# Transformer layer with differential attention, latent attention and gated output

A Trainium2 kernel in Tile, and a series of changes to it. Each change is traced through the code, then its result is given.

A prologue normalises and modulates the input into `hTh` and `hTl`, and `projections` multiplies them by weights split into high and low parts, spilling queries, keys and values to DRAM tiles. `mixing` then walks 32 steps, 16 of differential attention and 16 of latent attention, each covering 256 query columns of one head. TensorE forms scores, transposes and products in PSUM, ScalarE takes exponentials, and VectorE and GpSimd do the elementwise work. Between the steps 16 calls of `gate` write the halves of eight gate heads to `sg_d`; `diff_norm` reads heads 0 to 3 and `load_sg` reads heads 4 to 7. Dependencies recorded on each tile, DRAM tiles included, and a limited number of slots per tag order the engines and the transfers.

## The inputs

The reference program's inputs, by name, type and shape:

~~~text
x: float32 [1, 1024, 1024]
c: float32 [1, 1024]
positions: int32 [1, 1024]
rel_bias: float32 [32, 4]
ada_w: float32 [1, 1024, 3072]
ada_b: float32 [1, 3072]
norm_g: float32 [1, 1024]
w_in: float32 [1, 1024, 3008]
diff_q_norm: float32 [1, 64]
diff_k_norm: float32 [1, 64]
diff_lambda: float32 [1, 4, 64]
diff_sub_norm: float32 [1, 128]
mla_q_a_norm: float32 [1, 256]
mla_kv_a_norm: float32 [1, 128]
w_uq: float32 [1, 256, 768]
w_uk: float32 [1, 128, 512]
w_uv: float32 [1, 128, 512]
mla_q_norm: float32 [1, 192]
mla_k_norm: float32 [1, 192]
w_out: float32 [1, 1024, 1024]
~~~

## The kernel

This version passes the check below. Parts that the changes do not touch are left out, as marked.

~~~python
import math
from contextlib import ExitStack
import concourse.bass as bass
import concourse.tile as tile
from concourse import mybir
from concourse.masks import make_identity
F32 = mybir.dt.float32
F32R = mybir.dt.float32r
I32 = mybir.dt.int32
AF = mybir.ActivationFunctionType
ALU = mybir.AluOpType
AX = mybir.AxisListType
PSUM = bass.MemoryType.PSUM
DRAM = bass.MemoryType.DRAM
P = 128
S = 1024
D = 1024
NT = S // P
KT = D // P
EPS = 1e-6
BIG = 2.0 ** 100
MAGIC = 12582912.0
THRESH = (1, 2, 3, 4, 5, 6, 7, 8, 12, 16, 23, 32, 46, 64, 91)
LAM_INIT = 0.8 - 0.6 * math.exp(-0.3 * 0)
CQ, CKV = 256, 128
COL_DQ, COL_DK, COL_DV, COL_MLA, COL_G = 0, 512, 1024, 1536, 1984
INV_2PI_LIMBS = 6
W1 = 7
MID = 4
BANKS = {"a": 2, "b": 3, "c": 2, "t": 1}
GMIN = -88.0
FIRST = "acactc"
FILL = (1, 1, 1, 1, 1, 1, 1, 1, 1, 1, 0, 0)
STAGES = {"st": 2, "mst": 3}
EVAC = 300
WRAW = 5
W_LONG, W_ALL = 3, 8
PARTIAL = 2
ORDER = (12, 13, 14, 16, 15, 17, 18, 19)
M0_LOAD = 10
BIAS_AT = 4
BIAS_BUFS = 2
GAINS = 4
class Fused:
    def __init__(self, ctx, tc, ins, out, general, tagname, flag=None):
        self.flag = flag
        self.ctx, self.tc, self.nc = ctx, tc, tc.nc
        self.i, self.out = ins, out
        self.general = general
        self.pre = tagname
    def pool(self, ctx, name, bufs=1, **kw):
        return ctx.enter_context(self.tc.tile_pool(name=self.pre + name, bufs=bufs, **kw))
    def mm3(self, out, wh, wl, xh, xl, start, stop):
        t = self.nc.tensor
        t.matmul(out, wh, xh, start=start, stop=False)
        t.matmul(out, wh, xl, start=False, stop=False)
        t.matmul(out, wl, xh, start=False, stop=stop)
    def rstd(self, out, ss, scale, pool, tag="rs"):
        a, v = self.nc.scalar.activation, self.nc.vector
        n = out.shape[1]
        x = pool.tile([P, 8], F32, name="rsx", tag=f"{tag}vx", bufs=6)[:, :n]
        t = pool.tile([P, 8], F32, name="rst", tag=f"{tag}vt", bufs=6)[:, :n]
# ... lines 63 to 71 left out
    def act_tables(self):
        self.tc.keep_in_program_order(self.nc.scalar.preload_act_table_set("natural_log_exp_and_others"))
    def constants(self):
        nc, i = self.nc, self.i
        c = self.c = self.pool(self.ctx, "const")
        self.eps_t = c.tile([P, 1], F32, name="eps_t")
        nc.vector.memset(self.eps_t, EPS)
        self.ident_r, self.ones_r = (c.tile([P, P], F32R, name=n) for n in ("ident_r", "ones_r"))
        self.ident, self.ones = (t.bitcast(F32) for t in (self.ident_r, self.ones_r))
    def load_rows(self, d, rows, srcs):
        r = 0
        for src in srcs:
            m = src.shape[1] // P
            d(rows[r : r + m], src.rearrange("o (k p) -> (o k) p", p=P))
            r += m
    def columns(self, out, rows):
        n = rows.shape[0]
        t = self.bank("t", "cols")
        self.nc.tensor.transpose(t[:, 0:n], rows, self.ident[0:n, 0:n])
        self.nc.vector.tensor_copy(out, t[:, 0:n])
    def scratch(self, tag):
        return self.tmp.tile([P, 512], F32, name="scr", tag=tag, bufs=STAGES[tag])
# ... lines 94 to 102 left out
    def gain_products(self):
        nc, c, t = self.nc, self.c, self.gains
        v = nc.vector
        self.gd = c.tile([P, 64], F32, name="gd")
        self.gm = c.tile([P, 64], F32, name="gm")
        cols = c.tile([P, 6], F32, name="cols2")
        self.mqa, self.mkva, self.gsub, self.gmc = cols[:, 0:2], cols[:, 2:3], cols[:, 3:4], cols[:, 4:5]
        self.nlam = c.tile([P, 1], F32, name="nlam")
# ... lines 111 to 126 left out
    def rope_tables(self):
        nc, i, c = self.nc, self.i, self.c
        v = nc.vector
        self.cc = self.tmp.tile([P, NT, 64], F32, name="cc")
        self.sc = self.tmp.tile([P, NT, 64], F32, name="sc")
# ... lines 132 to 145 left out
        def reduce_turns(t):
            v.tensor_scalar(n, t, MAGIC, None, op0=ALU.add)
            v.tensor_scalar(n, n, -MAGIC, None, op0=ALU.add)
            v.tensor_tensor(t, t, n, op=ALU.subtract)
# ... lines 150 to 188 left out
        def series(out, first, last):
            v.tensor_scalar(out, y, (-1.0) ** (last // 2) / math.factorial(last), None, op0=ALU.mult)
            for d in range(last - 2, first, -2):
                stt(out, out, (-1.0) ** (d // 2) / math.factorial(d), y, op0=ALU.add, op1=ALU.mult)
# ... lines 193 to 201 left out
    def prologue(self):
# ... lines 203 to 208 left out
        self.sg_d = spill.tile([8, P, S], F32, name="sg_d")
        self.gate_d = spill.tile([1, D], F32, name="gate_d")
        self.vec_d = spill.tile([2, 4, 512], F32, name="vec_d")
        self.bias_d = spill.tile([2, 4, P, 256], F32, name="bias_d")
        self.md_d = spill.tile([2, 4, P, S], F32, name="md_d")
        self.dk_d, self.dq_d = (spill.tile([8, P, S], F32, name=f"d{n}_d") for n in "kq")
        self.mkp_d, self.mqp_d = (spill.tile([4, P, S], F32, name=f"mp{n}_d") for n in "kq")
        self.mk_d, self.mq_d = (spill.tile([4, P, S], F32, name=f"m{n}_d") for n in "kq")
        self.dv_d, self.mv_d = (spill.tile([4, P, NT, P], F32, name=f"{n}v_d") for n in "dm")
        hp = self.pool(self.hctx, "h")
        xp = self.pool(xctx, "x", side="right")
        ident = xp.tile([P, P], F32, name="ident")
# ... lines 221 to 223 left out
        self.hTh = hp.tile([P, KT, S], F32R, name="hTh")
        xT = [[hp.tile([P, 512], F32, name="xTk", tag="hl", bufs=2 * KT) for _ in range(KT)] for _ in range(2)]
# ... lines 226 to 236 left out
        def load_x(s):
            xt = xp.tile([P, D], F32, name="xt", tag="xt", bufs=NT)
            nc.sync.dma_start(xt, x[:, s, :])
            xs.append(xt)
        def load_ada(k):
            t = xp.tile([P, KT, 2, P], F32, name="ada", tag="ada", bufs=4)
            for h in range(2):
                js = slice(4 * h, 4 * h + 4)
                for g in range(2):
                    nc.sync.dma_start(t[:, js, g, :], ada[:, js, g, k * P : k * P + P])
            adas.append(t)
        self.pctx = ExitStack()
        pt = self.pt = self.pool(self.pctx, "ps0", space=PSUM)
        cols = c.tile([P, 24], F32, name="cols")
        rows = [xp.tile([n, P], F32, name=f"rows{n}") for n in (KT, 3 * KT)]
# ... lines 252 to 254 left out
        sc = self.silu_c = c.tile([P, KT], F32, name="silu_c")
        scz = xp.tile([P, KT, 32], F32, name="scz")
        v.memset(scz, 0.0)
        def silu_columns():
            c_col = c.tile([P, KT], F32, name="c_col")
# ... lines 260 to 265 left out
        ss = c.tile([P, NT], F32, name="ssx")
        rs = c.tile([P, NT], F32, name="rsx")
        self.ab = c.tile([P, KT, 2], F32, name="ab_mod")
        gs = {}
        def gemv(k):
            t = pt.tile([P, 512], F32, name="gv", tag="t", bufs=1)
            for j in range(KT):
                r = slice(32 * (j % 4), 32 * (j % 4) + 32)
                nc.tensor.matmul(t[r, 0:256], scz[:, j], adas[k][:, j].rearrange("p h n -> p (h n)"), start=j < 4, stop=j >= 4)
            gs[k] = xp.tile([P, 2, P], F32, name="gemv", tag="gemv", bufs=2)
            a.copy(gs[k].rearrange("p h n -> p (h n)"), t[:, 0:256])
        def modulation(k):
            g = gs.pop(k)
            m = pt.tile([P, 512], F32, name="mod", tag="t", bufs=1)
# ... lines 280 to 285 left out
        def squares(s):
            if s % 2:
                v.tensor_tensor_reduce(
                    out=junk[1], in0=xs[s], in1=xs[s], scale=1.0, scalar=0.0, op0=ALU.mult, op1=ALU.add, accum_out=ss[:, s : s + 1]
                )
            else:
                a.activation(junk[0], xs[s], AF.Square, accum_out=ss[:, s : s + 1])
        def inverse(s, n=2):
            self.rstd(rs[:, s : s + n], ss[:, s : s + n], 1.0 / D, c)
            for j in range(s, s + n):
                v.tensor_scalar(rows_r[:, j % 4], self.ones, rs[:, j : j + 1], None, op0=ALU.mult)
        def spread(b, tag):
            t = bank_for(tag)
            for j in range(4):
                nc.tensor.transpose(t[:, j * P : j * P + P], rows_r[:, j], self.ident)
            v.tensor_copy(rbc[b], t)
        def bank_for(tag):
            return pt.tile([P, 512], F32, name="xT", tag=tag, bufs=BANKS[tag])
        def transposed(b, j, k, t):
            nc.tensor.transpose(t[:, j * P : j * P + P], xs[4 * b + j][:, k * P : k * P + P], self.ident)
        def copied(b, k, t, act=False):
            if act:
                a.copy(xT[b][k], t)
            else:
                v.tensor_copy(xT[b][k], t)
        def modulated(b, k, src=None):
            h32 = xp.tile([P, 512], F32, name="h32", tag="h32", bufs=3)
            sl = slice(512 * b, 512 * b + 512)
            scale, shift = self.ab[:, k, 0:1], self.ab[:, k, 1:2]
            v.scalar_tensor_tensor(h32, xT[b][k] if src is None else src, scale, rbc[b], op0=ALU.mult, op1=ALU.mult)
            a.activation(self.hTh[:, k, sl], h32, AF.Identity, bias=shift)
            self.hTl[b].append(hp.tile([P, 512], F32R, name="hTl", tag="hl", bufs=2 * KT))
            v.scalar_tensor_tensor(self.hTl[b][k], h32, shift, self.hTh[:, k, sl].bitcast(F32), op0=ALU.add, op1=ALU.subtract)
        acc = {}
        def step(k, tiles, between={}):
            n = unit[2]
            hi, lo = unit[0][k], unit[1][k]
            for m, s in enumerate(tiles):
                if m in between:
                    between[m]()
                if k == 0:
                    tag = "aaccbbb"[s]
                    acc[s] = pt.tile([P, 512], F32, name="u1", tag=tag, bufs=BANKS[tag])
                x = self.hTh[:, k, s * P : s * P + P]
                nc.tensor.matmul(acc[s][:, :n], x, hi, start=k == 0, stop=False)
                nc.tensor.matmul(acc[s][:, :n], x, lo, start=False, stop=False)
            for m, s in enumerate(tiles):
                if m + len(tiles) in between:
                    between[m + len(tiles)]()
# ... lines 335 to 337 left out
        def load(k):
            load_ada(k)
            raws[k] = self.fetch_rows(COL_MLA, k, 448)
# ... lines 341 to 347 left out
        E = mybir.EngineType
        junk = [xp.tile([P, D], F32, name="junk", tag=f"junk{x}") for x in range(2)]
        rows_r = xp.tile([P, 4, P], F32, name="rows_r")
        rbc = [xp.tile([P, 512], F32, name=f"rbc{b}") for b in range(2)]
        split = lambda k: self.split_rows(unit, raws.pop(k), True)
        with self.tc.manual_schedule(engines={E.PE, E.DVE, E.Activation, E.Pool}):
            banks = [bank_for(t) for t in "aaccbb"]
            def turned(b, j, ks):
                for k in ks:
                    transposed(b, j, k, banks[k])
# ... lines 358 to 444 left out
    def bank(self, tag, name):
        return self.pt.tile([P, 512], F32, name=name, tag=tag, bufs=BANKS[tag])
    def fetch_rows(self, col, k, n):
        w = self.i["w_in"][0].rearrange("(k p) n -> p k n", p=P)
        raw = self.wp.tile([P, 512], F32, name="wraw", tag="wraw", bufs=WRAW)[:, :n]
        self.nc.sync.dma_start(raw, w[:, k, col : col + n])
        return raw
    def weight_pair(self):
        pool, bufs = (self.wp, W_LONG) if self.wn % W_ALL < W_LONG else (self.w2, W_ALL - W_LONG)
        self.wn += 1
        return [pool.tile([P, 512], F32R, name=f"w{x}", tag=f"w{x}", bufs=bufs) for x in "hl"]
    def split_rows(self, unit, raw, pool):
        nc = self.nc
        hi, lo, n = unit
        h, l = (t[:, :n] for t in self.weight_pair())
        nc.scalar.copy(h, raw)
        (nc.gpsimd if pool else nc.vector).tensor_tensor(l, raw, h.bitcast(F32), op=ALU.subtract)
        hi.append(h)
        lo.append(l)
    def load_unit(self, col, n):
        unit = [], [], n
        for k in range(KT):
            self.split_rows(unit, self.fetch_rows(col, k, n), k % 2)
        return unit
    def unit_mm(self, acc, s, k, unit):
        hi, lo, n = unit
        sl = slice(s * P, s * P + P)
        self.mm3(acc[:, :n], self.hTh[:, k, sl], self.hTl[s // 4][k][:, (s % 4) * P : (s % 4) * P + P], hi[k][:, :n], lo[k][:, :n], k == 0, k == KT - 1)
    def evac_qk(self, ps, s, dst, gain):
        nc, v, tmp = self.nc, self.nc.vector, self.tmp
        sq = tmp.tile([P, 512], F32, name="sq", tag="sq", bufs=2)
        nc.scalar.activation(sq, ps, AF.Square)
        ss = tmp.tile([P, 8], F32, name="ss", tag="ss", bufs=6)
        v.tensor_reduce(ss, sq.rearrange("p (g n) -> p g n", g=8), axis=AX.X, op=ALU.add)
        r = tmp.tile([P, 8], F32, name="r", tag="r", bufs=6)
        self.rstd(r, ss, 1.0 / 64, tmp)
        x = tmp.tile([P, 8, 64], F32, name="xn", tag="xn", bufs=2)
# ... lines 482 to 484 left out
        xx = tmp.tile([P, 8, 2, 64], F32R, name="xx", tag="xx", bufs=2)
        nc.scalar.copy(xx[:, :, 0], x)
        v.tensor_tensor(xx[:, :, 1], x, xx[:, :, 0].bitcast(F32), op=ALU.subtract)
        def transpose():
            for b in range(2):
                t = self.pt.tile([P, 4, P], F32R, name="kt", tag="t", bufs=1)
                for j in range(4):
                    nc.tensor.transpose(t[:, j, :], xx[:, 4 * b + j].rearrange("p x n -> p (x n)"), self.ident_r)
                self.spill(dst, 4 * b, s, t, a=b == 0)
        return transpose
    def spill(self, dst, h0, s, t, a=True, scale=None, tag="st"):
        nc = self.nc
        st = self.tmp.tile([P, 4, P], F32, name="st", tag=tag, bufs=STAGES[tag])
        src = t.bitcast(F32)
        if scale is not None:
            nc.scalar.activation(st, src, AF.Identity, scale=scale)
        elif a:
            nc.scalar.copy(st, src)
        else:
            nc.vector.tensor_copy(st, src)
        (nc.scalar if a or scale is not None else nc.sync).dma_start(dst[h0 : h0 + 4].rearrange("h p t -> p h t")[:, :, s * P : s * P + P], st)
    def evac_v(self, t, s, dst, a):
        st = self.tmp.tile([P, 512], F32, name="vst", tag="vst", bufs=2)
        if a:
            self.nc.scalar.copy(st, t)
        else:
            self.nc.vector.tensor_copy(st, t)
        (self.nc.scalar if a else self.nc.sync).dma_start(dst.rearrange("h p s n -> p h s n")[:, :, s, :], st.rearrange("p (h n) -> p h n", h=4))
    def mla_evac(self, t, s):
        lat = self.lat[s] = self.tmp.tile([P, 448], F32, name="lat", tag="lat", bufs=NT)
        if s % 2 == 0:
            self.nc.scalar.copy(lat, t[:, 0:448])
        else:
            self.nc.vector.tensor_copy(lat, t[:, 0:448])
    def mla_latent(self, s):
        v, a, tmp, lat = self.nc.vector, self.nc.scalar, self.tmp, self.lat[s]
        sq = tmp.tile([P, 512], F32, name="sq", tag="sq", bufs=2)
        ss = tmp.tile([P, 8], F32, name="ss", tag="ss", bufs=6)
        r = tmp.tile([P, 8], F32, name="r", tag="r", bufs=6)
# ... lines 524 to 529 left out
    def mla_weights(self):
        nc, v, a, i, tmp = self.nc, self.nc.vector, self.nc.scalar, self.i, self.tmp
        def load(src, n, g, nm):
            hi = tmp.tile([P, n], F32R, name=f"{nm}h")
            lo = tmp.tile([P, n], F32R, name=f"{nm}l")
            w = n if n <= 512 else n // 2
            for c0 in range(0, n, w):
                sl = slice(c0, c0 + w)
                raw = self.wp.tile([P, 512], F32, name="wraw", tag="wraw", bufs=WRAW)[:, :w]
                nc.sync.dma_start(raw, src[:, sl])
                a.activation(hi[:, sl], raw, AF.Identity, scale=g)
                v.scalar_tensor_tensor(lo[:, sl], raw, g, hi[:, sl].bitcast(F32), op0=ALU.mult, op1=ALU.subtract)
            return hi, lo
        uq = i["w_uq"][0].rearrange("(k p) n -> p k n", p=P)
# ... lines 544 to 546 left out
    def rope(self, out, src, nh, s):
        g = self.nc.gpsimd
        t = self.tmp.tile([P, 4, 64], F32, name="rt", tag="rt", bufs=1)[:, :nh, :]
        bc = lambda x: x.unsqueeze(1).to_broadcast([P, nh, x.shape[-1]])
        g.tensor_tensor(t[:, :, 0:32], src[:, :, 32:64], bc(self.sc[:, s, 0:32]), op=ALU.mult)
        g.tensor_tensor(t[:, :, 32:64], src[:, :, 0:32], bc(self.sc[:, s, 32:64]), op=ALU.mult)
        g.tensor_tensor(out, src, bc(self.cc[:, s, :]), op=ALU.mult)
        g.tensor_tensor(out, out, t, op=ALU.add)
    def split(self, hi, lo, src):
        g = self.nc.gpsimd
        g.tensor_scalar(hi, src, 1.0, 0.0, op0=ALU.mult, op1=ALU.add)
        g.tensor_tensor(lo, src, hi.bitcast(F32), op=ALU.subtract)
    def mla_tile(self, s):
        nc, v, a, tmp, pt = self.nc, self.nc.vector, self.nc.scalar, self.tmp, self.pt
        lat = self.lat.pop(s)
        kpe = tmp.tile([P, 1, 64], F32, name="kpe", tag="kpe", bufs=1)
        self.rope(kpe, lat[:, 384:448].unsqueeze(1), 1, s)
        kps = tmp.tile([P, 1], F32, name="kps", tag="kps", bufs=4)
        sq = tmp.tile([P, 512], F32, name="sq", tag="msq", bufs=2)
        a.activation(sq[:, 0:64], kpe[:, 0, :], AF.Square, accum_out=kps)
        nc.gpsimd.tensor_tensor(kpe[:, 0, :], kpe[:, 0, :], self.gm, op=ALU.mult)
        t = pt.tile([P, 3, P], F32, name="ct", tag="b", bufs=3)
        for j in range(3):
            nc.tensor.transpose(t[:, j, :], lat[:, j * P : j * P + P], self.ident)
        ch = tmp.tile([P, 3, P], F32R, name="ch", tag="ch", bufs=1)
        cl = tmp.tile([P, 3, P], F32R, name="cl", tag="cl", bufs=1)
        a.copy(ch, t)
        v.tensor_tensor(cl, t, ch.bitcast(F32), op=ALU.subtract)
        yield
        kn = pt.tile([P, 4, P], F32, name="kn", tag="b", bufs=3)
        self.mm3(kn.rearrange("p h n -> p (h n)"), ch[:, 2], cl[:, 2], *self.wk, True, True)
        ksq = tmp.tile([P, 4, P], F32, name="ksq", tag="msq", bufs=2)
        a.activation(ksq, kn, AF.Square)
        kss = tmp.tile([P, 4], F32, name="kss", tag="kss", bufs=4)
        v.tensor_reduce(kss, ksq, axis=AX.X, op=ALU.add)
        v.tensor_scalar(kss, kss, kps[:, 0:1], None, op0=ALU.add)
        kr = tmp.tile([P, 4], F32, name="krs", tag="krs", bufs=4)
        self.rstd(kr, kss, 1.0 / 192, tmp, "mrs")
        kf = tmp.tile([P, 4, P], F32, name="kf", tag="kf", bufs=1)
        v.tensor_tensor(kf, kn, kr.unsqueeze(2).to_broadcast([P, 4, P]), op=ALU.mult)
        kp = tmp.tile([P, 4, 64], F32, name="kp", tag="kp", bufs=1)
# ... lines 588 to 590 left out
        kk = tmp.tile([P, 4, 2, 64], F32R, name="kk", tag="kk", bufs=1)
        self.split(kk[:, :, 0], kk[:, :, 1], kp)
        vv = pt.tile([P, 512], F32, name="vv", tag="b", bufs=3)
        self.mm3(vv, ch[:, 2], cl[:, 2], *self.wv, True, True)
        self.evac_v(vv, s, self.mv_d, True)
        qn = tmp.tile([P, 4, P], F32, name="qn", tag="qn", bufs=1)
        qp = tmp.tile([P, 4, 64], F32, name="qp", tag="qp", bufs=1)
        for b in range(2):
            qq = pt.tile([P, 2, 192], F32, name="qu", tag="b", bufs=3)
# ... lines 600 to 603 left out
            qsq = tmp.tile([P, 2, 192], F32, name="qsq", tag="msq", bufs=2)
            a.activation(qsq, qq, AF.Square)
            qss = tmp.tile([P, 2], F32, name="qss", tag="qss", bufs=4)
            v.tensor_reduce(qss, qsq, axis=AX.X, op=ALU.add)
            qr = tmp.tile([P, 2], F32, name="qrs", tag="qrs", bufs=4)
# ... lines 609 to 613 left out
        qk = tmp.tile([P, 4, 2, 64], F32R, name="qk", tag="qk", bufs=1)
        self.split(qk[:, :, 0], qk[:, :, 1], qp)
        yield
        for dst, src, gain in ((self.mk_d, kf, self.gmc[:, 0:1]), (self.mq_d, qn, None)):
            t = pt.tile([P, 4, P], F32, name="kqt", tag="b", bufs=3)
            for h in range(4):
                nc.tensor.transpose(t[:, h, :], src[:, h, :], self.ident)
            self.spill(dst, 0, s, t, scale=gain, tag="mst")
        yield
        for dst, src in ((self.mkp_d, kk), (self.mqp_d, qk)):
            t = pt.tile([P, 4, P], F32R, name="kqp", tag="b", bufs=3)
            for h in range(4):
                nc.tensor.transpose(t[:, h, :], src[:, h].rearrange("p x n -> p (x n)"), self.ident_r)
            self.spill(dst, 0, s, t, a=False, tag="mst")
    def projections(self):
        nc, v, a = self.nc, self.nc.vector, self.nc.scalar
# ... lines 630 to 643 left out
        def token_unit(unit, evac, gate=None):
            for s in range(NT):
# ... lines 646 to 650 left out
                if len(late) > 1:
                    fn = late.pop(0)
                    if fn is not None:
                        fn()
                for step in mla.pop(0):
                    next(step, None)
                if gate is not None:
                    next(gate, None)
                count[0] += 1
# ... lines 660 to 667 left out
    def gate_weights(self, h):
        nc = self.nc
        w = self.i["w_in"][0].rearrange("(k p) n -> p k n", p=P)
        col = COL_G + h * P
        out = []
        for b in range(2):
            raw = self.wp.tile([P, 4, P], F32, name="wraw", tag="wraw", bufs=WRAW)
            nc.sync.dma_start(raw, w[:, 4 * b : 4 * b + 4, col : col + P])
            self.wn -= self.wn % W_ALL if self.wn % W_ALL >= W_LONG else 0
            hi, lo = (t.rearrange("p (k n) -> p k n", k=4) for t in self.weight_pair())
            nc.scalar.copy(hi, raw)
            (nc.vector if b else nc.gpsimd).tensor_tensor(lo, raw, hi.bitcast(F32), op=ALU.subtract)
            out.append((hi, lo))
        return out
    def gate_tile(self, unit, h, q, tag):
        v, a = self.nc.vector, self.nc.scalar
        t = self.bank(tag, "u")
        ts = slice(q * 512, q * 512 + 512)
        for k in range(KT):
            hi, lo = unit[k // 4]
            self.mm3(t, hi[:, k % 4], lo[:, k % 4], self.hTh[:, k, ts], self.hTl[q][k], k == 0, k == KT - 1)
        st = self.wp.tile([P, 512], F32, name="sgt", tag="wraw", bufs=WRAW)
        v.tensor_scalar(st, t, GMIN, None, op0=ALU.max)
        self.store("g")
        a.activation(st, st, AF.Exp, scale=-1.0)
        a.activation(st, st, AF.Ln, bias=self.ones[:, 0:1])
        a.activation(st, st, AF.Exp, scale=-1.0)
        v.tensor_tensor(st, st, t, op=ALU.mult)
        self.stores["g"] = self.sg_d[h][:, ts], st
    def output_gate(self):
        nc, v, i = self.nc, self.nc.vector, self.i
        ada = i["ada_w"][0].rearrange("(k p) n -> p k n", p=P)
        sums = []
        for q in range(2):
            cs = slice(2 * D + q * 512, 2 * D + q * 512 + 512)
            g = self.tmp.tile([P, 512], F32, name="gsum", tag="gsum", bufs=2)
            sums.append(g)
            v.memset(g, 0.0)
            nc.gpsimd.dma_start(g[0:1, :], i["ada_b"][0:1, cs])
            for k in range(KT):
                t = self.wp.tile([P, 512], F32, name="adag", tag="wraw", bufs=WRAW)
                nc.sync.dma_start(t, ada[:, k, cs])
                v.scalar_tensor_tensor(g, t, self.silu_c[:, k : k + 1], g, op0=ALU.mult, op1=ALU.add)
                if k % 2:
                    yield
        for q, g in enumerate(sums):
            t = self.bank("t", "gps")
            nc.tensor.matmul(t, self.ones, g, start=True, stop=True)
            v.tensor_copy(g[0:1, :], t[0:1, :])
            nc.sync.dma_start(self.gate_d[:, q * 512 : q * 512 + 512], g[0:1, :])
        yield
    def bias_steps(self):
        if self.general:
            return
        nc, v, i, tmp = self.nc, self.nc.vector, self.i, self.tmp
        tile = lambda: tmp.tile([P, 512], F32, name="bias", tag="bias", bufs=BIAS_BUFS)
        small = lambda n, dt=F32: tmp.tile([n, P], dt, name="small", tag="small", bufs=6)
# ... lines 725 to 734 left out
        self.split(rh, rl, rb)
        yield
        t = self.bank("c", "bv")
        for x in (rh, rl):
            nc.tensor.matmul(t, x, ohr, start=x is rh, stop=x is rl)
        vec = [tile()[0:4].bitcast(F32R) for _ in range(2)]
        v.tensor_copy(vec[0], t[0:4, :])
        v.tensor_tensor(vec[1], t[0:4, :], vec[0].bitcast(F32), op=ALU.subtract)
        for x in range(2):
            nc.sync.dma_start(self.vec_d[x], vec[x].bitcast(F32))
        yield
        for n in range(4):
            g, x = n // 2, n % 2
            r = tile()
            src = self.vec_d[x, 2 * g : 2 * g + 1, 0:1]
            nc.sync.dma_start(flat(r), bass.AP(src.tensor, src.offset, [[1, P], [512, 2], [1, 256]]))
            yield
            t = self.bank("c", "bt")
            nc.tensor.matmul(t, flr, r.bitcast(F32R), start=True, stop=True)
# ... lines 754 to 757 left out
    def load_split(self, src, hi, lo, pool=None, eng=None):
        pool, tag = (pool, "oraw") if pool else (self.m0, "raw")
        raw = pool.tile([P, 512], F32, name="raw", tag=tag, bufs=2)
        self.nc.sync.dma_start(raw, src)
        self.nc.scalar.copy(hi, raw)
        (eng or self.nc.gpsimd).tensor_tensor(lo, raw, hi.bitcast(F32), op=ALU.subtract)
    def load_v(self, pool, tag, src):
        n = src.shape[1]
        vh, vl = (pool.tile([P, n, P], F32R, name=f"v{x}", tag=tag, bufs=2) for x in "hl")
        for q in range(n // 4):
            part = lambda t: t[:, 4 * q : 4 * q + 4].rearrange("p s n -> p (s n)")
            self.load_split(part(src), part(vh), part(vl))
        return [(vh[:, j], vl[:, j]) for j in range(n)]
    def diff_operands(self, h):
# ... lines 772 to 774 left out
        if not self.general:
            b = dp.tile([P, 2, 256], F32, name="bias", tag="bias", bufs=2)
# ... lines 777 to 780 left out
        for half in range(2):
            q = dp.tile([P, 2, 2, 512], F32, name=f"dq{half}", tag="dq", bufs=2)
# ... lines 783 to 785 left out
            if half == 0:
                for c in range(2):
                    k = dp.tile([P, S], F32, name=f"dk{c}", tag="dk", bufs=4)
# ... lines 789 to 791 left out
    def mla_operands(self, h, half):
        pool = self.mp if half else self.m0
        d = self.nc.sync.dma_start
        ts = slice(half * 512, half * 512 + 512)
        kh, kl = (pool.tile([P, 512], F32R, name=f"mk{x}", tag="mk", bufs=3) for x in "hl")
        kp = pool.tile([P, 512], F32, name="mkp", tag="mk", bufs=3)
        q = pool.tile([P, 2, 512], F32R, name="mq", tag="mq", bufs=2)
        qp = pool.tile([P, 2, 512], F32, name="mqp", tag="mq", bufs=2)
        src = self.mqp_d[h].rearrange("(x r) t -> r x t", x=2)
        for r in (0, 64):
            d(qp[r : r + 64], src[:, :, ts])
        d(kp, self.mkp_d[h][:, ts])
        self.load_split(self.mk_d[h][:, ts], kh, kl, eng=self.nc.vector)
        self.load_split(self.mq_d[h][:, ts], q[:, 0], q[:, 1], eng=self.nc.vector)
        return kh, kl, kp.bitcast(F32R), q, qp.bitcast(F32R)
    def mla_values(self, h, half):
        return self.load_v(self.mp if half else self.m0, "mv", self.mv_d[h][:, 4 * half : 4 * half + 4])
    def scores(self, passes, extra, gtile, p, mx, sm, whole):
        nc = self.nc
        klen = p.shape[1]
        if not self.general and not extra:
            nc.gpsimd.memset(p[0:64, klen - 64 :], BIG)
        if self.general:
# ... lines 815 to 820 left out
        for c0, n in chunks:
# ... lines 822 to 824 left out
            ops = passes(c0, w)
            for j, (q, k) in enumerate(ops):
                self.last_mm = nc.tensor.matmul(lg[:, :w], q, k, start=j == 0, stop=j == len(ops) - 1 and not add)
            for j, m in enumerate(add):
                w = min(n, 256)
                self.last_mm = nc.tensor.matmul(lg[:, n - w : n], self.ident_r, m[:, 256 - w : 256], start=False, stop=j == len(add) - 1)
# ... lines 831 to 833 left out
            else:
                m = n if extra or c0 + n < klen else n - 64
                nc.vector.tensor_scalar(
                    o[:, :m], lg[:, :m], 1.0, mx if c0 else None, op0=ALU.mult, op1=ALU.min, accum_out=mx
# ... lines 838 to 843 left out
        if self.general:
            nc.vector.tensor_reduce(mx, p, axis=AX.X, op=ALU.min)
        nc.scalar.activation(p, p, AF.Exp, bias=mx, scale=-1.0, accum_out=sm)
    def ptile(self, c, pr, klen):
        if self.general:
            t = self.dp.tile([P, S], F32, name=f"p{c}", tag=f"p{c}", bufs=2 - c)
        elif c:
            t = self.dp.tile([P, S], F32, name="p1", tag="p1", bufs=2)
        else:
            t = self.dp.tile([P, (pr % 2 + 3) * 256], F32, name="p0", tag=f"p0_{pr % 2}", bufs=2)
        return t[:, :klen]
    def mla_ptile(self, pr, klen):
        if self.general:
            t = self.mp.tile([P, S], F32, name="p0", tag="p0", bufs=2)
        else:
            t = (self.mp if pr > 1 else self.m0).tile([P, (pr + 1) * 256], F32, name="p0", tag=f"p0_{pr}", bufs=2)
        return t[:, :klen]
    def general_tile(self, row, i, pool):
        if not self.general:
            return None
        t = pool.tile([P, S], F32, name="gt", tag="gt", bufs=1)
        self.nc.sync.dma_start(t, self.gen_d[row, i])
        return t
    def transpose_probs(self, pr, ptiles):
# ... lines 868 to 870 left out
        for b in range(nkb // 2):
            t = self.bank("a", "pt")
            if b == nkb // 2 - 1 and not self.general:
                order = [None, (2 * b + 1, 1), (2 * b, 0), (2 * b, 1)]
                h, l = self.last
# ... lines 876 to 878 left out
            else:
                order = [(2 * b, 0), (2 * b, 1), (2 * b + 1, 0), (2 * b + 1, 1)]
                h = self.ap.tile([P, 512], F32R, name="pTh", tag="pTh", bufs=3)
                l = self.ap.tile([P, 512], F32R, name="pTl", tag="pTl", bufs=3)
                lo = 0
                out[2 * b] = (h[:, 0:256], l[:, 0:256])
                out[2 * b + 1] = (h[:, 256:512], l[:, 256:512])
            for j, e in enumerate(order):
                if e is not None:
                    nc.tensor.transpose(t[:, j * P : j * P + P], ptiles[e[1]][:, e[0] * P : e[0] * P + P], self.ident)
            nc.scalar.copy(h[:, lo:512], t[:, lo:512])
            nc.vector.tensor_tensor(l[:, lo:512], t[:, lo:512], h[:, lo:512].bitcast(F32), op=ALU.subtract)
        return out
    def av(self, pT, vals):
        acc = self.bank("c", "acc")
        n = len(pT)
        for j in range(n):
            ph, pl = pT[j]
            self.mm3(acc[:, 0:256], *vals[j], ph, pl, j == 0, j == n - 1)
        return acc[:, 0:256]
    def diff_probs(self, opnd, h, pr):
# ... lines 900 to 902 left out
        for j in range(2):
            i = 2 * pr + j
            klen = S if self.general else (i + 1) * P
            mx = ap.tile([P, 2], F32, name="mx", tag="mx", bufs=6)
            sm = ap.tile([P, 2], F32, name="sm", tag="sm", bufs=6)
# ... lines 908 to 921 left out
    def diff_out(self, vv, h, pr, ptiles):
        pT = self.transpose_probs(pr, ptiles)
        acc = self.av(pT, vv)
        o = self.dp.tile([P, 256], F32, name="o", tag="o", bufs=3)
        self.nc.scalar.copy(o, acc)
        hi = self.dp.tile([P, 256], F32R, name="sqd", tag="sqd", bufs=2)
        lo = self.dp.tile([P, 256], F32R, name="sql", tag="sql", bufs=1)
        self.nc.scalar.activation(hi, o, AF.Square)
        g = self.nc.gpsimd
        sq = self.dp.tile([P, 256], F32, name="sq", tag="sq", bufs=1)
# ... lines 932 to 934 left out
    def store(self, what):
        if what in self.stores:
            self.nc.scalar.dma_start(*self.stores.pop(what))
    def diff_norm(self, h, pr, o, hi, lo):
        nc, v, a = self.nc, self.nc.vector, self.nc.scalar
        sl = slice(pr * 256, pr * 256 + 256)
        self.store("o")
        sg = self.dp.tile([P, 256], F32, name="sgs", tag="sgs", bufs=1)
        nc.sync.dma_start(sg, self.sg_d[h][:, sl])
        ms = self.bank("c", "ms")
        for x in (hi, lo):
            nc.tensor.matmul(ms[:, 0:256], self.ones_r, x, start=x is hi, stop=x is lo)
        ms = ms[:, 0:256]
        a.activation(ms, ms, AF.Ln, bias=self.eps_t, scale=1.0 / P)
        a.activation(ms, ms, AF.Exp, scale=-0.5)
        v.scalar_tensor_tensor(o, o, self.gsub[:, 0:1], ms, op0=ALU.mult, op1=ALU.mult)
        nc.gpsimd.tensor_tensor(sg, o, sg, op=ALU.mult)
        a.copy(hi, sg)
        hi = hi.bitcast(F32)
        nc.gpsimd.tensor_tensor(o.bitcast(F32R), sg, hi, op=ALU.subtract)
        nc.scalar.dma_start(self.md_d[0, h][:, sl], hi)
        self.stores["o"] = self.md_d[1, h][:, sl], o
    def mla_probs(self, opnd, h, pr):
        nc, v, ap = self.nc, self.nc.vector, self.ap
        ptiles = []
        for j in range(2):
            i = 2 * pr + j
            klen = S if self.general else (i + 1) * P
            mx = ap.tile([P, 2], F32, name="mx", tag="mx", bufs=6)
            sm = ap.tile([P, 2], F32, name="sm", tag="sm", bufs=6)
            sl = slice(i % 4 * P, i % 4 * P + P)
            q, qp = opnd[i // 4][3:]
            def passes(c0, w):
                kh, kl, kp = (t[:, c0 % 512 : c0 % 512 + w] for t in opnd[c0 // 512][:3])
                return [(q[:, 0, sl], kh), (q[:, 0, sl], kl), (q[:, 1, sl], kh), (qp[:, 0, sl], kp), (qp[:, 1, sl], kp)]
            p = self.mla_ptile(pr, klen)
            self.scores(passes, [], self.general_tile(4, i, self.mp), p, mx[:, 0:1], sm[:, 0:1], False)
            v.reciprocal(sm[:, 0:1], sm[:, 0:1])
            nc.gpsimd.tensor_scalar(p, p, sm[:, 0:1], 0.0, op0=ALU.mult, op1=ALU.add)
            ptiles.append(p)
        return ptiles
    def mla_out(self, vv, h, pr, ptiles):
        pT = self.transpose_probs(pr, ptiles)
        acc = self.av(pT, vv)
        sl = slice(pr * 256, pr * 256 + 256)
        self.nc.vector.tensor_tensor(self.sg[h][:, sl], acc, self.sg[h][:, sl], op=ALU.mult)
    def mixing(self):
# ... lines 982 to 987 left out
        self.stores = {}
        zf = dp.tile([P, 256], F32, name="zf", tag="sqd", bufs=2)[:, 0:P]
        v.memset(zf, 0.0)
        self.last = tuple(ap.tile([P, 512], F32R, name=f"last{x}") for x in "hl")
# ... lines 992 to 994 left out
        vals = {"d": self.load_v(dp, "dv", self.dv_d[0])}
        gates = [(h, q) for h in range(8) for q in range(2)]
        todo = [(s, q) for q in range(2) for s in (6, 7, 4, 5, 2, 3, 0, 1)]
        outs = list(todo)
# ... lines 999 to 1001 left out
        def gate(tag="t", after=None):
            h, q = gates.pop(0)
            if q == 0 and h < 7:
                units[h + 1] = self.gate_weights(h + 1)
            with ExitStack() as c:
                if after is not None:
                    c.enter_context(self.tc.issue_after(after.ins))
                self.gate_tile(units[h], h, q, tag)
                if not gates:
                    self.store("g")
        def load_sg(h):
            self.sg[h] = (rp if h else mp).tile([P, S], F32, name=f"sg{h}")
            nc.sync.dma_start(self.sg[h], self.sg_d[4 + h])
        def pair(pool, tag, n, bufs):
            return tuple(pool.tile([P, n], F32R, name=f"{tag}{x}", tag=tag, bufs=bufs) for x in "hl")
        def load_wout(j, q):
            wo[j, q] = pair(rp if q else mp, "wo", 512, 8)
            self.load_split(i["w_out"][0][j * P : j * P + P, q * 512 : q * 512 + 512], *wo[j, q], pool=mp)
        def products(acc, s, q, heads, first, last, cols=slice(0, 512)):
            sl = slice(s * P, s * P + P)
            for j in heads:
                (oh, ol), (wh, wl) = mixed[j], wo[j, q]
                self.mm3(acc[:, cols], oh[:, sl], ol[:, sl], wh[:, cols], wl[:, cols], j == first, j == last)
        def partial():
            if todo:
                s, q = todo.pop(0)
                acc = self.bank("t", "o")
                products(acc, s, q, range(4), 0, 3)
                sl = slice(q * 512, q * 512 + 512)
                res[s, q] = rp.tile([P, 512], F32, name=f"res{s}{q}")
                v.tensor_tensor(res[s, q], acc, og[:, sl], op=ALU.mult)
        def add_input(s, q):
            t = self.m0.tile([P, 512], F32, name="x", tag="raw", bufs=2)
            nc.sync.dma_start(t, x[:, s, q * 512 : q * 512 + 512])
            nc.gpsimd.tensor_tensor(res[s, q], res[s, q], t, op=ALU.add)
        def finish(acc, s, q, cols=slice(0, 512)):
            sl = slice(q * 512 + cols.start, q * 512 + cols.stop)
            t = rp.tile([P, 512], F32, name="yt", tag="yt", bufs=2)[:, cols]
            r = res[s, q][:, cols]
            v.tensor_tensor(t, acc[:, cols], og[:, sl], op=ALU.mult)
            v.tensor_tensor(r, t, r, op=ALU.add)
            nc.sync.dma_start(y[:, s, sl], r)
        def split_mixed(h, sl):
            hi, lo = mixed[4 + h]
            a.copy(hi[:, sl], self.sg[h][:, sl])
            v.tensor_tensor(lo[:, sl], self.sg[h][:, sl], hi[:, sl].bitcast(F32), op=ALU.subtract)
        steps = [(k, h, pr) for k in "dm" for h in range(4) for pr in range(4)]
        steps[-4:] = steps[:-5:-1]
        if not self.general:
            steps[12:20] = [steps[n] for n in ORDER]
        last_d = max(n for n, s in enumerate(steps) if s[0] == "d")
        first_m = min(n for n, s in enumerate(steps) if s[0] == "m")
        pending, norm = [], None
        for n in range(len(steps) + 2):
# ... lines 1056 to 1066 left out
            if n < len(steps):
                k, h, pr = steps[n]
                if (k, h) not in opnds:
                    opnds[k, h] = self.diff_operands(h) if k == "d" else [self.mla_operands(h, x) for x in range(2)]
                pending.append((k, h, pr, (self.diff_probs if k == "d" else self.mla_probs)(opnds[k, h], h, pr)))
            if n == 0:
                for tag in FIRST:
                    gate(tag)
                if self.flag is not None:
                    position_flag(nc, i, self.flag, dp.tile([P, 512], F32, name="pos", tag="p1", bufs=2), self.bank("c", "pf"), self.ones)
            if n == 15:
                og = mp.tile([P, D], F32, name="gate")
# ... lines 1079 to 1081 left out
            if norm is not None:
                norm()
                norm = None
                if n > last_d and all(p[0] == "m" for p in pending) and "r" not in vals:
                    vals["r"] = True
                    self.store("o")
                    dctx.close()
                    rp = self.pool(self.rctx, "res", side="right")
                    raw = [[rp.tile([P, S], F32, name="mixd", tag="mix", bufs=8) for _ in range(2)] for _ in range(4)]
                    for ts in (slice(768, 1024), slice(256, 768), slice(0, 256),):
                        for j in range(4):
                            for m in range(2):
                                nc.sync.dma_start(raw[j][m][:, ts], self.md_d[m, j][:, ts])
                    for j in range(4):
                        mixed[j] = [t.bitcast(F32R) for t in raw[j]]
                    for j in range(4):
                        load_wout(j, 1)
            lag = 0 if self.general or n >= len(steps) else 1 if n < first_m else 2
            while len(pending) > lag:
                k, h, pr, p = pending.pop(0)
                if k == "d":
                    norm = self.diff_out(vals[k], h, pr, p)
# ... lines 1104 to 1116 left out
            elif "r" in vals and todo:
                for _ in range(PARTIAL):
                    partial()
                if len(todo) in (0, 8):
                    for j in range(4):
                        load_wout(4 + j, 0 if todo else 1)
                if not todo:
                    for j in range(4):
                        mixed[4 + j] = pair(rp, "mix", S, 8)
# ... lines 1126 to 1132 left out
        groups = [(g, q) for q in range(2) for g in ((6, 7, 4, 5), (2, 3, 0, 1))]
        for n, (g, q) in enumerate(groups):
            accs = [self.bank(tags[(4 * n + m) % 8], "o") for m in range(4)]
            if n == 0:
# ... lines 1137 to 1149 left out
    def general_tiles(self):
# ... lines 1151 to 1153 left out
        self.gen_d = dp.tile([5, NT, P, S], F32, name="gen_d")
        with ExitStack() as ctx:
            tp = self.pool(ctx, "gen")
            pos = i["positions"]
            ki = tp.tile([P, S], I32, name="ki")
            nc.sync.dma_start(ki, pos.to_broadcast([P, S]))
            qi = tp.tile([P, NT], I32, name="qi")
            nc.sync.dma_start(qi, pos.rearrange("o (t p) -> p (o t)", p=P))
            rb = tp.tile([P, P], F32, name="rb")
            nc.sync.dma_start(rb, i["rel_bias"].rearrange("b h -> (b h)").unsqueeze(0).to_broadcast([P, P]))
            def limbs(src, shape, nm):
                out = []
                for j, (sh, msk) in enumerate(((12, None), (None, 4095), (6, 63))):
                    t = tp.tile(shape, I32, name=f"{nm}t", tag=f"{nm}t")
                    if sh is not None:
                        v.tensor_scalar(t, src, sh, None, op0=ALU.arith_shift_right)
                        if msk is not None:
                            v.tensor_scalar(t, t, msk, None, op0=ALU.bitwise_and)
                    else:
                        v.tensor_scalar(t, src, msk, None, op0=ALU.bitwise_and)
                    f = tp.tile(shape, F32, name=f"{nm}{j}")
# ... lines 1175 to 1179 left out
            for t in range(NT):
                dh = tp.tile([P, S], F32, name="dh", tag="dh", bufs=2)
                rel = tp.tile([P, S], F32, name="rel", tag="rel", bufs=2)
                v.tensor_scalar(dh, kh, qh[:, t : t + 1], None, op0=ALU.subtract)
                v.tensor_scalar(rel, kc, qc[:, t : t + 1], None, op0=ALU.subtract)
                mask = tp.tile([P, S], F32, name="mask", tag="mask", bufs=2)
# ... lines 1186 to 1190 left out
                n = tp.tile([P, S], F32, name="n", tag="n", bufs=2)
                v.scalar_tensor_tensor(n, rel, -1.0, rel, op0=ALU.mult, op1=ALU.max)
                bk = tp.tile([P, S], F32, name="bk", tag="bk", bufs=2)
# ... lines 1194 to 1196 left out
                for h in range(4):
                    b = tp.tile([P, S], F32, name="b", tag="b", bufs=2)
                    for k in range(32):
                        if k == 16:
                            continue
                        one = tp.tile([P, S], F32, name="one", tag="one", bufs=2)
# ... lines 1203 to 1208 left out
    def run(self):
        self.constants()
        if self.general:
            self.general_tiles()
        self.prologue()
        self.projections()
        self.mixing()
# ... lines 1216 to 1218 left out
    def part(n, dtype=F32):
        nonlocal used
        used += n
        return tile[:, used - n : used].bitcast(dtype)
# ... lines 1223 to 1251 left out
def hybrid_layer(tc, ins, out, mode="both"):
    with ExitStack() as ctx:
        nc = tc.nc
        flag = ctx.enter_context(tc.tile_pool(name="flag", bufs=1)).tile([1, 1], I32, name="flag") if mode == "both" else None
# ... lines 1256 to 1266 left out
_INS = [
# ... lines 1268 to 1282 left out
def kernel(**inputs):
# ... lines 1284 to 1288 left out
    for name in _INS:
        a = _np.ascontiguousarray(inputs[name])
        arrays[f"in_{name}_dram"] = a
        args[name] = nc.dram_tensor(f"in_{name}_dram", a.shape, mybir.dt.from_np(a.dtype), kind="ExternalInput").ap()
    a = _constants()
    arrays["in_cst_dram"] = a
    args["cst"] = nc.dram_tensor("in_cst_dram", a.shape, F32, kind="ExternalInput").ap()
    out = nc.dram_tensor("out_0_dram", (1, S, D), F32, kind="ExternalOutput").ap()
# ... lines 1297 to 1301 left out
~~~

## The check

Each version is built for the chip and then run in the instruction-level simulator with its race detector on. The run must end, and the outputs must be finite and agree with the reference within bounds. A version can fail by a data race (a PSUM bank conflict among them), a semaphore race, a deadlock, NaN or inf, wrong values, a read of memory that it has not written, or a refusal by the build. The simulator fills memory that was never written with NaN and refuses most reads of bytes that still belong to an earlier tile. Tile gives a tile its slot at its first write; tiles of one tag take their slots in the order in which the code first writes them, while other ready work may be reordered; a deadlock over slots is found when the kernel is built.

## Change 1, to the kernel above

~~~diff
--- before.py
+++ after.py
@@ -502,14 +502,14 @@
             nc.scalar.copy(st, src)
         else:
             nc.vector.tensor_copy(st, src)
-        (nc.scalar if a or scale is not None else nc.sync).dma_start(dst[h0 : h0 + 4].rearrange("h p t -> p h t")[:, :, s * P : s * P + P], st)
+        nc.sync.dma_start(dst[h0 : h0 + 4].rearrange("h p t -> p h t")[:, :, s * P : s * P + P], st)
     def evac_v(self, t, s, dst, a):
         st = self.tmp.tile([P, 512], F32, name="vst", tag="vst", bufs=2)
         if a:
             self.nc.scalar.copy(st, t)
         else:
             self.nc.vector.tensor_copy(st, t)
-        (self.nc.scalar if a else self.nc.sync).dma_start(dst.rearrange("h p s n -> p h s n")[:, :, s, :], st.rearrange("p (h n) -> p h n", h=4))
+        self.nc.sync.dma_start(dst.rearrange("h p s n -> p h s n")[:, :, s, :], st.rearrange("p (h n) -> p h n", h=4))
     def mla_evac(self, t, s):
         lat = self.lat[s] = self.tmp.tile([P, 448], F32, name="lat", tag="lat", bufs=NT)
         if s % 2 == 0:
@@ -688,12 +688,11 @@
             self.mm3(t, hi[:, k % 4], lo[:, k % 4], self.hTh[:, k, ts], self.hTl[q][k], k == 0, k == KT - 1)
         st = self.wp.tile([P, 512], F32, name="sgt", tag="wraw", bufs=WRAW)
         v.tensor_scalar(st, t, GMIN, None, op0=ALU.max)
-        self.store("g")
         a.activation(st, st, AF.Exp, scale=-1.0)
         a.activation(st, st, AF.Ln, bias=self.ones[:, 0:1])
         a.activation(st, st, AF.Exp, scale=-1.0)
         v.tensor_tensor(st, st, t, op=ALU.mult)
-        self.stores["g"] = self.sg_d[h][:, ts], st
+        self.nc.sync.dma_start(self.sg_d[h][:, ts], st)
     def output_gate(self):
         nc, v, i = self.nc, self.nc.vector, self.i
         ada = i["ada_w"][0].rearrange("(k p) n -> p k n", p=P)
@@ -932,13 +931,9 @@
         g.tensor_tensor(sq, o, o, op=ALU.mult)
         g.tensor_tensor(lo, sq, hi.bitcast(F32), op=ALU.subtract)
         return lambda: self.diff_norm(h, pr, o, hi, lo)
-    def store(self, what):
-        if what in self.stores:
-            self.nc.scalar.dma_start(*self.stores.pop(what))
     def diff_norm(self, h, pr, o, hi, lo):
         nc, v, a = self.nc, self.nc.vector, self.nc.scalar
         sl = slice(pr * 256, pr * 256 + 256)
-        self.store("o")
         sg = self.dp.tile([P, 256], F32, name="sgs", tag="sgs", bufs=1)
         nc.sync.dma_start(sg, self.sg_d[h][:, sl])
         ms = self.bank("c", "ms")
@@ -952,8 +947,8 @@
         a.copy(hi, sg)
         hi = hi.bitcast(F32)
         nc.gpsimd.tensor_tensor(o.bitcast(F32R), sg, hi, op=ALU.subtract)
-        nc.scalar.dma_start(self.md_d[0, h][:, sl], hi)
-        self.stores["o"] = self.md_d[1, h][:, sl], o
+        for x, t in enumerate((hi, o)):
+            nc.sync.dma_start(self.md_d[x, h][:, sl], t)
     def mla_probs(self, opnd, h, pr):
         nc, v, ap = self.nc, self.nc.vector, self.ap
         ptiles = []
@@ -985,7 +980,6 @@
         self.m0 = self.pool(self.rctx, "mla0", side="right")
         dp = self.dp = self.pool(dctx, "diff", side="right")
         units = {0: self.gate_weights(0)}
-        self.stores = {}
         zf = dp.tile([P, 256], F32, name="zf", tag="sqd", bufs=2)[:, 0:P]
         v.memset(zf, 0.0)
         self.last = tuple(ap.tile([P, 512], F32R, name=f"last{x}") for x in "hl")
@@ -1007,8 +1001,6 @@
                 if after is not None:
                     c.enter_context(self.tc.issue_after(after.ins))
                 self.gate_tile(units[h], h, q, tag)
-                if not gates:
-                    self.store("g")
         def load_sg(h):
             self.sg[h] = (rp if h else mp).tile([P, S], F32, name=f"sg{h}")
             nc.sync.dma_start(self.sg[h], self.sg_d[4 + h])
@@ -1084,7 +1076,6 @@
                 norm = None
                 if n > last_d and all(p[0] == "m" for p in pending) and "r" not in vals:
                     vals["r"] = True
-                    self.store("o")
                     dctx.close()
                     rp = self.pool(self.rctx, "res", side="right")
                     raw = [[rp.tile([P, S], F32, name="mixd", tag="mix", bufs=8) for _ in range(2)] for _ in range(4)]
~~~

The change issues every store of `spill`, `evac_v`, `gate_tile` and `diff_norm` on `nc.sync` as soon as its data is traced, and removes `store` and the `stores` dictionary. Two things are to be checked: whether the `wraw`, `sqd` and `o` slots are still released without a circular wait among transfers on `nc.sync`, and whether every `sg_d` and `md_d` slice is written before it is loaded.

In `gate_weights` each `wraw` tile is loaded, copied and subtracted within one trip of the loop. In `gate_tile`, `v.tensor_scalar` first writes `st` and the new store reads it last, in the same call. When these functions first write a `wraw` tile, none of their earlier ones has code left to run, against `WRAW = 5` slots. `hi` (tag `sqd`, 2 slots) and `o` (3 slots) start in `diff_out` and end with the stores of `diff_norm`, which `norm()` traces before the next `diff_out`. `spill` and `evac_v` write and store each of their tiles in one call. Each of these slot waits points back to earlier code, so the earliest unplaced instruction can always be placed, and no circle forms on `nc.sync`.

`FIRST` traces six gates at `n == 0`, before the first `norm()`. The diff moves no `sg_d` store later in the code and moves no load. The `mix` loads stand after the last `norm()`, behind `all(p[0] == "m" for p in pending)`, so all 16 pairs of `md_d` stores precede them. The dependency recorded on each DRAM tile makes a load wait for the stores it reads.

Verdict: it passes the check.

Result: the version passed the check.

## Change 2, to the kernel above

~~~diff
--- before.py
+++ after.py
@@ -502,7 +502,7 @@
             nc.scalar.copy(st, src)
         else:
             nc.vector.tensor_copy(st, src)
-        (nc.scalar if a or scale is not None else nc.sync).dma_start(dst[h0 : h0 + 4].rearrange("h p t -> p h t")[:, :, s * P : s * P + P], st)
+        nc.sync.dma_start(dst[h0 : h0 + 4].rearrange("h p t -> p h t")[:, :, s * P : s * P + P], st)
     def evac_v(self, t, s, dst, a):
         st = self.tmp.tile([P, 512], F32, name="vst", tag="vst", bufs=2)
         if a:
@@ -693,7 +693,7 @@
         a.activation(st, st, AF.Ln, bias=self.ones[:, 0:1])
         a.activation(st, st, AF.Exp, scale=-1.0)
         v.tensor_tensor(st, st, t, op=ALU.mult)
-        self.stores["g"] = self.sg_d[h][:, ts], st
+        self.nc.sync.dma_start(self.sg_d[h][:, ts], st)
     def output_gate(self):
         nc, v, i = self.nc, self.nc.vector, self.i
         ada = i["ada_w"][0].rearrange("(k p) n -> p k n", p=P)
@@ -952,8 +952,8 @@
         a.copy(hi, sg)
         hi = hi.bitcast(F32)
         nc.gpsimd.tensor_tensor(o.bitcast(F32R), sg, hi, op=ALU.subtract)
-        nc.scalar.dma_start(self.md_d[0, h][:, sl], hi)
-        self.stores["o"] = self.md_d[1, h][:, sl], o
+        for x, t in enumerate((hi, o)):
+            nc.sync.dma_start(self.md_d[x, h][:, sl], t)
     def mla_probs(self, opnd, h, pr):
         nc, v, ap = self.nc, self.nc.vector, self.ap
         ptiles = []
~~~

The change issues the stores of `spill`, `gate_tile` and `diff_norm` on `nc.sync` directly, while the `self.store` calls stay and `evac_v` keeps its queues. Two things are to be checked: whether the remaining `self.store` calls are harmless with nothing entered in `stores`, and whether the `nc.sync` order leaves no load waiting on a slot of `st`, `wraw` or `o` that a later store must free.

`store` does nothing unless `what in self.stores`, and `mixing` creates that dictionary empty. The two assignments to `stores["g"]` and `stores["o"]` are the lines that the diff replaces. The calls in `gate_tile`, in `gate`, in `diff_norm` and before `dctx.close()` therefore issue nothing. Their data is still written: `gate_tile` ends with its own `sg_d` store, and `diff_norm` stores `hi` to index 0 and `o` to index 1 of `md_d`, 16 times, before the `mix` loads that follow the last `norm()`.

`spill` writes `st` with one copy or activation and reads it with the store that follows; the tags have 2 and 3 slots. `st` in `gate_tile` is stored in the call that creates it, and `gate_weights` finishes each `raw` in its own trip, with 5 `wraw` slots. `o` has 3 slots and is stored before the next `diff_out` makes another. A tile that reuses one of these slots is first written by code after the last access to the tile that held it. A load on `nc.sync` thus waits only for earlier code, and no store depends on a later load.

Verdict: it passes the check.

Result: the version passed the check.

## Change 3, to the kernel above

~~~diff
--- before.py
+++ after.py
@@ -952,8 +952,8 @@
         a.copy(hi, sg)
         hi = hi.bitcast(F32)
         nc.gpsimd.tensor_tensor(o.bitcast(F32R), sg, hi, op=ALU.subtract)
-        nc.scalar.dma_start(self.md_d[0, h][:, sl], hi)
-        self.stores["o"] = self.md_d[1, h][:, sl], o
+        for x, t in enumerate((hi, o)):
+            nc.sync.dma_start(self.md_d[x, h][:, sl], t)
     def mla_probs(self, opnd, h, pr):
         nc, v, ap = self.nc, self.nc.vector, self.ap
         ptiles = []
~~~

The change makes `diff_norm` store `hi` and `o` to `md_d` on `nc.sync` at once, instead of `hi` on `nc.scalar` and `o` through `stores["o"]`. Two things are to be checked: whether both halves of `md_d` are complete before the `mix` tiles load them, and whether the `sqd` and `o` slots can be reused without a circular wait behind these stores on `nc.sync`.

The new loop pairs index 0 with `hi` and index 1 with `o`, the same destinations in `md_d` as the removed lines. Each of the 16 calls covers 256 columns, and 4 values of `pr` fill the 1024 columns of a head. `norm()` runs before the next `diff_out`, and the `mix` loads come only after a `norm()` with `n > last_d` and no differential step in `pending`. All 32 stores are then traced. The Trainium skill's page "DMA: Bandwidth & Descriptors" says that a shared queue does not order a read after a write; here the dependency recorded on the DRAM tile `md_d` makes each load wait for the stores it overlaps.

The stores need `sg`, whose tag `sgs` has 1 slot. Its load waits for the previous call's readers of `sg`, the last of them the GpSimd subtraction, and that subtraction needs no later transfer. `hi` uses 2 slots and `o` 3, and both are finished when `diff_norm` ends. The next tile in either tag is first written by later code, so the slot waits behind these stores point backwards and close no circle.

Verdict: it passes the check.

Result: the version passed the check.

## Change 4, on top of change 1

~~~diff
--- before.py
+++ after.py
@@ -672,7 +672,7 @@
         out = []
         for b in range(2):
             raw = self.wp.tile([P, 4, P], F32, name="wraw", tag="wraw", bufs=WRAW)
-            nc.sync.dma_start(raw, w[:, 4 * b : 4 * b + 4, col : col + P])
+            nc.scalar.dma_start(raw, w[:, 4 * b : 4 * b + 4, col : col + P])
             self.wn -= self.wn % W_ALL if self.wn % W_ALL >= W_LONG else 0
             hi, lo = (t.rearrange("p (k n) -> p k n", k=4) for t in self.weight_pair())
             nc.scalar.copy(hi, raw)
@@ -686,6 +686,7 @@
         for k in range(KT):
             hi, lo = unit[k // 4]
             self.mm3(t, hi[:, k % 4], lo[:, k % 4], self.hTh[:, k, ts], self.hTl[q][k], k == 0, k == KT - 1)
+            yield
         st = self.wp.tile([P, 512], F32, name="sgt", tag="wraw", bufs=WRAW)
         v.tensor_scalar(st, t, GMIN, None, op0=ALU.max)
         a.activation(st, st, AF.Exp, scale=-1.0)
~~~

The change issues the weight loads of `gate_weights` on `nc.scalar` and adds a `yield` after each `mm3` in `gate_tile`. Two things are to be checked: whether the `wraw` loads on `nc.scalar` can wait for their slots without blocking the work that frees them, and whether each call of `gate_tile` in `gate` runs its body through to the store into `sg_d`.

In `gate_weights` a `wraw` tile is loaded, then read by `nc.scalar.copy(hi, raw)` and by the subtraction in the same trip, and `WRAW` gives five slots. A load on `nc.scalar` that waits for a slot waits for readers traced before it, and none of those readers needs the new load. The queue change closes no circle.

`gate_tile` now contains `yield`, so calling it only builds a generator. `gate` has the bare statement `self.gate_tile(units[h], h, q, tag)`; nothing there calls `next` on the object or loops over it. The matmuls, the activations and `self.nc.sync.dma_start(self.sg_d[h][:, ts], st)` are never traced. `gates.pop(0)` still runs, so all 16 gates count as done while 0 of 16 half-head slices of `sg_d` are stored.

That store is the only printed line that writes `sg_d`. `load_sg` copies `self.sg_d[4 + h]`, a whole head of 128 × 1024 elements, and `diff_norm` loads 256 columns of heads 0 to 3. With no writer there is no dependency to wait for, and these loads bring in the NaN of unwritten memory.

Verdict: it produces NaN or inf.

Result: the version produced NaN or inf.

~~~text
NonfiniteError: sg_d_68 has 131072 nan elements, 100%
~~~
